# A change to a kernel

A Trainium2 kernel in raw Bass. Each change is traced through the code before it is run; then its result is given, and at the end why.

## The inputs

From the reference program:

~~~python
D_MODEL = 1024
BATCH = 1
SEQ = 512
DEPTH = 2
MLA_HEADS = 8
MLA_NOPE_DIM = 128
MLA_ROPE_DIM = 64
MLA_V_DIM = 128
MLA_Q_RANK = 384
MLA_KV_RANK = 256
ROPE_THETA = 10000.0
SWA_Q_HEADS = 16
SWA_KV_HEADS = 4
SWA_HEAD_DIM = 64
WINDOW = 128
REL_BUCKETS = 32
REL_MAX_DIST = 128
D_FF = 4 * D_MODEL
BLOCK = 128
LN_EPS = 1e-5
RMS_EPS = 1e-6
DEPTH_2 = 1
CONV_W = D_MODEL // 2
N_HEADS = 8
HEAD_DIM = (D_MODEL - CONV_W) // N_HEADS
ATTN_W = N_HEADS * HEAD_DIM
IN_COLS = 3 * CONV_W + 3 * ATTN_W
CONV_K = 3
D_FF_2 = 2816
PLE_DIM = 256
DILATED_PAIRS = ((128, 1), (512, 4), (2048, 16))
EPS = 1e-6
_drawn_inputs = setup_inputs
def setup_inputs(seed=0):
    out = dict(first_inputs(seed))
    for name, value in second_inputs(seed + 1).items():
        if name != "x":
            out[name + "_2"] = value
    return out
def setup_inputs(seed=0):
    import zlib
    import numpy as np
    out = dict(_drawn_inputs(seed))
    spreads = {}
    factors = {'mla_g_q': 8.0,
     'mla_g_kv': 8.0,
     'swa_sinks': 8.0,
     'rel_bias': 3.158,
     'conv_b_2': 8.0,
     'q_norm_g_2': 4.221,
     'k_norm_g_2': 4.064,
     'ffn_conv_b_2': 8.0,
     'g_ple_2': 21.594}
    for name, (base, spread) in spreads.items():
        noise = np.random.default_rng([zlib.crc32(name.encode()), seed]).standard_normal(out[name].shape)
        drawn = base * np.exp(spread * noise) if base else spread * noise
        out[name] = __import__('jax').numpy.asarray(drawn.astype(out[name].dtype))
    for name, factor in factors.items():
        out[name] = (out[name] * factor).astype(out[name].dtype)
    return out
~~~

## The kernel

This version passes the check below. Parts that the changes do not touch are left out, as marked.

~~~python
from contextlib import ExitStack
import numpy as np
import concourse.bass as bass
from concourse import mybir
ALU = mybir.AluOpType
ACT = mybir.ActivationFunctionType
F32 = mybir.dt.float32
F32R = mybir.dt.float32r
RSQRT = ACT.Abs_reciprocal_sqrt
P = 128
T = 512
D = 1024
KT = D // P
BANK = 512
SLAB = 2048
# ... lines 16 to 19 left out
HEAD_SCALE = 64.0 ** -0.5
# ... lines 21 to 28 left out
SWA_OUT = 53
# ... lines 30 to 50 left out
X_IN, MLA_O, LN_0, LN_1, SWA_O, LN_2, LN_3, MIX_Y, FFN_X, PLE_X = 0, 8, 16, 32, 48, 56, 72, 88, 96, 104
HALF = T // 2
PIECES = ((0, 1), (1, 2), (2, 4), (4, 6), (6, 8))
# ... lines 54 to 57 left out
def place(g):
    if g in THIRDS:
        return 2
    return (g + sum(g > n for n in THIRDS)) % 2
# ... lines 62 to 65 left out
APART = 256
# ... lines 67 to 69 left out
def half_cols(h):
    return slice(HALF * h, HALF * (h + 1))
# ... lines 72 to 79 left out
VEC = {}
# ... lines 81 to 91 left out
        first = [max(0, i - 1) if band else 0 for i in range(4)]
        self.key0 = [f * P for f in first]
        self.tiles = [list(range(first[i], i + 1)) for i in range(4)]
# ... lines 95 to 113 left out
def program(nc, slabs, x_t, ple_t, vecs, rel_bias, onehot, line_mask, rope, mats, causal, dilated, out):
    ctx = ExitStack()
    with ctx:
        def sem(name):
            return ctx.enter_context(nc.semaphore(name))
# ... lines 119 to 121 left out
        w_hi = [keep(f"w_hi{s}", [P, SLAB + APART // 4], F32R) for s in range(2)]
        w_lo = [keep(f"w_lo{s}", [P, SLAB + APART // 4], F32R) for s in range(2)]
        act_hi = keep("act_hi", [P, KT, T], F32R)
        act_lo = keep("act_lo", [P, KT, T], F32R)
# ... lines 126 to 129 left out
        tmp = keep("tmp", [P, 2, 2, T])
# ... lines 131 to 134 left out
        sum1 = keep("sum1", [P, T])
        sum2 = keep("sum2", [P, T])
        rstd = keep("rstd", [P, T])
# ... lines 138 to 147 left out
        ps = ctx.enter_context(nc.psum_tensor("ps", [P, 8, BANK], F32))
        floors = [0]
        def part(floor, *specs):
            made = []
            with ExitStack() as shared:
                if floor:
                    floors[0] += 1
                    shared.enter_context(nc.sbuf_tensor(f"floor{floors[0]}", [P, floor], F32))
# ... lines 156 to 198 left out
        gate, gconv, silu, ffh, top = part(
# ... lines 200 to 209 left out
        cast_hi, cast_lo = sem("cast_hi"), sem("cast_lo")
        slab_done = sem("slab_done")
        slab_read = sem("slab_read")
        act_ready = sem("act_ready")
        x_landed = [sem(f"x_landed{i}") for i in range(len(PIECES))]
# ... lines 215 to 218 left out
        sq_done = sem("sq_done")
        sum_ready, mean_done = sem("sum_ready"), sem("mean_done")
        half_done, half_read = sem("half_done"), sem("half_read")
# ... lines 222 to 232 left out
        line_done, line_ready, line_stored, rows_stored = (sem("line_done"), sem("line_ready"),
                                                           sem("line_stored"), sem("rows_stored"))
        strips_landed, late_strips_landed = sem("strips_landed"), sem("late_strips_landed")
        v_zeroed, u_zeroed = sem("v_zeroed"), sem("u_zeroed")
# ... lines 237 to 243 stand in the diff
        last_done, last_read = sem("last_done"), sem("last_read")
        p_split, sig_done, out_ready, stored = (sem("p_split"), sem("sig_done"),
                                                          sem("out_ready"), sem("stored"))
        class Attention:
# ... lines 248 to 266 left out
        def col(name, i=0):
            at = VEC[name] + i
# ... lines 269 to 273 left out
        def head_values(g, e):
            b = banks(g)
            return ps[:, b:b + 2, :].rearrange("p t (x e c) -> p (t x) e c", e=2, c=64)[:, :, e, :]
        assert all(slab_width(g) == SLAB for g in range(SWA_KV, FFN_A_DOWN))
        def banks(g):
            flip = MLA_OUT <= g < MLP0 or g >= MIX_OUT
            return 2 * ((g + flip) % 2)
# ... lines 281 to 283 left out
            return ap3d.rearrange("p m (h c) -> p m h c", h=2)
        def pair_bank(half, p):
            return 4 * p if half else 2 + 3 * p
        def rope_bank(n):
# ... lines 288 to 295 stand in the diff
            return (0, 1, 2, 7, 3, 4, 5, 6)[t]
        def out_banks(g):
            return 4 if g - 2 in AFTER_NORM else banks(g)
        block = ctx.enter_context(nc.Block())
        @block.sync
        def _(sp):
# ... lines 302 to 307 stand in the diff
                             (cossin[:, :, :], rope), (strip[:, :], causal)):
                sp.dma_start(dst, src).then_inc(const_landed, 16)
            with sp.Fori(1, SLABS // 2) as n:
                for s in range(2):
                    sp.wait_ge(cast_lo, n * 2 + (s - 1))
                    sp.dma_start(stage[s][:, :], slabs[bass.ds(n * 2 + s, 1)].rearrange("a p w -> p (a w)"))\
                      .then_inc(landed[s], 16)
        @block.gpsimd
        def _(pool):
            nc.gpsimd.memset(tmp[:, 0, 0, 0:3 * P], 0.0).then_inc(warm_set, 1)
# ... lines 318 to 324 left out
            pool.wait_ge(sum_ready, SUM_READY["ffn"])
            nc.gpsimd.memset(gate[:, :, 0:2], 0.0).then_inc(u_zeroed, 1)
        @block.scalar
        def _(act):
            links = [0]
            def link(ins):
                links[0] += 1
                ins.then_inc(act_link, 1)
                act.wait_ge(act_link, links[0])
            def cast(g, more=0, width=None):
                if g >= SLABS:
                    return
                s, p, w = g % 2, place(g), width or slab_width(g)
                act.wait_ge(landed[s], 16 * (g // 2 + s) + more * 8)
                if g >= 2:
                    act.wait_ge(slab_done, place_free(g) + more)
                o = first_weight(g)
                nc.scalar.activation(w_hi[p][:, o:o + w], stage[s][:, 0:w], ACT.Copy).then_inc(cast_hi, 1)
# ... lines 343 to 346 left out
            def wide_roots(name, dst, square, sums, scale):
                act.wait_ge(wide_sum, WIDE[name])
                link(nc.scalar.activation(dst, sums, RSQRT, scale=float(scale), bias=eps[:, 1:2]))
                nc.scalar.activation(square, dst, ACT.Square, scale=float((scale / 2) ** 0.5)).then_inc(wide_root, 1)
            def half_roots(n, h):
                act.wait_ge(mean_done, 2 * n + h + 1)
                nc.scalar.activation(sum1[:, half_cols(h)], ps[:, 4 + 2 * h, 0:HALF], ACT.Square).then_inc(mean_squared, 1)
                act.wait_ge(half_var, 2 * n + h + 1)
                link(nc.scalar.activation(sum2[:, half_cols(h)], stat[:, half_cols(h)], RSQRT))
                nc.scalar.activation(sum1[:, half_cols(h)], sum2[:, half_cols(h)], ACT.Square, scale=float(0.5 ** 0.5))                    .then_inc(half_root, 1)
            def rstd_copy(name, dst, bank):
                act.wait_ge(spread_done, NORM[name])
                nc.scalar.activation(dst[:, :], ps[:, bank, :], ACT.Copy).then_inc(rstd_ready, 1)
# ... lines 360 to 413 left out
            nc.scalar.activation(tmp[:, 0, 0, :], ps[:, b, :], ACT.Square).then_inc(c_read, 1)
# ... lines 415 to 420 left out
            for half in range(2):
# ... lines 422 to 447 left out
                def mla_out(u):
                    act.wait_ge(mla.mixed, u + 1)
                    nc.scalar.activation(act_hi[:, u, :], ps[:, 6 + u % 2, :], ACT.Copy).then_inc(mla.out_hi, 1)
# ... lines 451 to 460 left out
            def load_bias(u, heads, done):
                at = 2 * P * (u % 8)
                act.dma_start(strips[:, at:at + 2 * P * heads].rearrange("p (h j) -> p h j", h=heads),
# ... lines 464 to 475 stand in the diff
                def squares(h, j):
                    c = half_cols(h)
                    if h == 0:
                        act.wait_ge(half_read, 3 * n + j)
                    else:
                        act.wait_ge(slab_read, first + j + 1)
                    nc.scalar.activation(tmp[:, j % 2, :, c], y[:, 2 * j:2 * j + 2, c], ACT.Square)\
                        .then_inc(sq_done, 1)
                def apply(h, pairs):
                    c = half_cols(h)
                    for p in pairs:
                        act.wait_ge(norm_z, 8 * n + 4 * h + p + 1)
                        for t in (2 * p, 2 * p + 1):
                            ins = nc.scalar.activation(y[:, t, c], y[:, t, c], ACT.Identity, bias=col(beta, t),
                                                       scale=col(gain, t))
                        link(ins)
                        if last:
                            for t in (2 * p, 2 * p + 1):
                                ins = nc.scalar.activation(act_hi[:, t, c], y[:, t, c], ACT.Copy,
                                                           scale=col("g_mix", t))
                        else:
                            ins = nc.scalar.activation(act_hi[:, 2 * p:2 * p + 2, c], y[:, 2 * p:2 * p + 2, c],
                                                       ACT.Copy)
                        ins.then_inc(norm_hi, 1)
# ... lines 500 to 512 left out
            def mlp(first, layer):
                def up(g, j, more, done, by_half=False):
                    b = out_banks(g)
                    act.wait_ge(slab_done, g + 1 + more)
                    act.wait_ge(slab_read, g - 1 + more)
# ... lines 518 to 553 left out
            for e in range(2):
                ins = nc.scalar.activation(sv_hi[:, :, 128 * e:128 * e + 64], head_values(g + 1, e), ACT.Copy)
# ... lines 556 to 624 left out
            def qk_hi(half, p):
                g = (DIL_A, DIL_B)[half]
                dst, raw, scale = ((dq_hi, tmp[:, 0, :, :], HEAD_SCALE), (dk_hi, k_raw, 1.0))[p]
# ... lines 628 to 699 left out
            def rms_out(read, count, tiles, n, gain):
# ... lines 701 to 704 left out
                squares = p_raw if gain == "g_ffn" and n == 3 else tmp[:, n % 2, :, :]
                nc.scalar.activation(squares[:, 0:len(tiles), :], y[:, tiles[0]:tiles[-1] + 1, :],
                                     ACT.Square).then_inc(sq_done, 1)
# ... lines 708 to 729 left out
            wide_roots("ffn", sum2[:, :], rstd[:, :], ps[:, 7, :], 1.0)
            load_table(ACT.Silu)
            for rnd, (first, down, before, count) in enumerate(((FFN_A, FFN_A_DOWN, 0, FF_A),
                                                                (FFN_B, FFN_B_DOWN, FF_A, FF_B))):
# ... lines 734 to 750 stand in the diff
            load_table(RSQRT)
            for j in range(8):
                rms_out(slab_read, FFN_B_DOWN + j + 1, [j], j, "g_ple")
                cast(FFN_B_DOWN + j + 2)
            wide_roots("ple", sum2[:, :], rstd[:, :], ps[:, 7, :], 1.0)
# ... lines 756 to 776 left out
        def _(dve):
            links = [0]
            def link(ins):
                links[0] += 1
                ins.then_inc(dve_link, 1)
                dve.wait_ge(dve_link, links[0])
# ... lines 783 to 786 left out
            def cast(g, more=0, width=None):
                if g >= SLABS:
                    return
                s, p, w = g % 2, place(g), width or slab_width(g)
                dve.wait_ge(cast_hi, g + 1 + more)
                o = first_weight(g)
                split(w_lo[p][:, o:o + w], stage[s][:, 0:w], w_hi[p][:, o:o + w]).then_inc(cast_lo, 1)
            def mean_squares(name, bank, scale, width=4, at=0):
                dve.wait_ge(tok_sums, NORM[name])
                nc.vector.tensor_scalar(tok_v[:, at:at + width], ps[:, bank, at:at + width], float(scale), RMS_EPS, ALU.mult,
                                        ALU.add).then_inc(var_ready, 1)
            def invert_root(name, width=4, at=0):
# ... lines 799 to 804 left out
                nc.vector.scalar_tensor_tensor(r, q, 1.5, s, ALU.add, ALU.mult).then_inc(tok_ready, 1)
# ... lines 806 to 812 left out
            def bias(a, prob, u, table, floor=None):
                h, at = a.h, a.score_banks[u % 2]
# ... lines 815 to 817 left out
                for m, group in enumerate(h.groups):
                    dve.wait_ge(a.scored, scored_before(a, u, m) + 1)
                    for i in group:
                        bank, c = h.place[i]
# ... lines 822 to 842 left out
                    nc.vector.tensor_scalar(part, part, rden[:, n + i:n + i + 1], None, ALU.mult)\
                        .then_inc(a.normed, 1)
            def turn_lo(a, pt_hi, pt_lo, u):
                for n, w in enumerate(a.h.segments):
# ... lines 847 to 872 stand in the diff
                    return nc.vector.scalar_tensor_tensor(part, part, ALPHA, source, ALU.mult, ALU.add)
                return nc.vector.tensor_tensor(part, part, source, ALU.add)
            def add_out(g, t, more=0, scaled=False):
                b = banks(g)
                dve.wait_ge(slab_done, g + 1 + more)
                source = ps[:, 2:8:5, :] if g == SWA_OUT else ps[:, b:b + 2, :]
# ... lines 879 to 890 stand in the diff
                    if h == 0:
# ... lines 892 to 898 stand in the diff
                        dve.wait_ge(half_read, 3 * n + j)
                    else:
                        dve.wait_ge(slab_read, first + j + 1)
                    link(nc.vector.tensor_tensor(sum1[:, c], sum1[:, c], y[:, t, c], ALU.add))
                    ins = nc.vector.tensor_tensor(sum1[:, c], sum1[:, c], y[:, t + 1, c], ALU.add)
                    if j == 3:
                        ins.then_inc(sum_ready, 1)
                    else:
                        link(ins)
                    dve.wait_ge(sq_done, 7 * n + 3 * h + j + 1)
                    link(nc.vector.tensor_tensor(sum2[:, c], sum2[:, c], tmp[:, j % 2, 0, c], ALU.add))
                    ins = nc.vector.tensor_tensor(sum2[:, c], sum2[:, c], tmp[:, j % 2, 1, c], ALU.add)
                    if j == 3:
                        ins.then_inc(sum_ready, 1)
# ... lines 913 to 920 left out
                def statistics(h):
                    c, bank = half_cols(h), 5 + 2 * h
# ... lines 923 to 926 left out
                    nc.vector.tensor_scalar(v, v, 0.0, LN_EPS, ALU.max, ALU.add).then_inc(half_var, 1)
# ... lines 928 to 932 left out
                def scale(h, p):
                    c = half_cols(h)
                    nc.vector.tensor_tensor(y[:, 2 * p:2 * p + 2, c], y[:, 2 * p:2 * p + 2, c],
                                            over_tiles(rstd[:, c], 2), ALU.mult).then_inc(norm_z, 1)
                def lo(h, p):
# ... lines 938 to 943 left out
                    else:
                        pair_ = slice(2 * p, 2 * p + 2)
                        split(act_lo[:, pair_, c], y[:, pair_, c], act_hi[:, pair_, c]).then_inc(act_ready, 2)
# ... lines 947 to 952 left out
                link(centre(0, 4, 4))
                add_half(1, 1)
                scale(0, 2)
                scale(0, 3)
                lo(0, 0)
                lo(0, 1)
                cast(first + 4)
                add_half(1, 2)
                lo(0, 2)
# ... lines 962 to 969 stand in the diff
                scale(1, 0)
                scale(1, 1)
                link(centre(1, 4, 4))
                for p in range(4):
                    lo(1, p)
                    if p < 2:
                        scale(1, p + 2)
            def mlp(first, layer):
                def up(g, j, more, done, by_half=False):
# ... lines 979 to 1001 left out
            for p, (a, b) in enumerate(PIECES):
# ... lines 1003 to 1008 left out
                split(w_lo[0][:, c], stage[0][:, c], w_hi[0][:, c]).then_inc(cast_lo if last else first_lo, 1)
                dve.wait_ge(x_hi, p + 1)
                split(act_lo[:, a:b, :], y[:, a:b, :], act_hi[:, a:b, :]).then_inc(act_ready, b - a)
# ... lines 1012 to 1037 left out
            nc.vector.tensor_copy(mark[:, :], sum1[:, 0:1]).then_inc(c_split, 1)
# ... lines 1039 to 1041 left out
            nc.vector.tensor_tensor(sum1[:, :], sum1[:, :], tmp[:, 1, 0, :], ALU.add).then_inc(sum_ready, 1)
            nc.vector.tensor_copy(sum2[:, :], tmp[:, 1, 1, :]).then_inc(slab_read, 1)
            cast(3)
            link(wide_step("mla_q", stat[:, :], sum1[:, :], ps[:, 4, :], D / Q_RANK))
            dve.wait_ge(c_read, 4)
            nc.vector.tensor_copy(negmax[:, 1:2], sum1[:, 0:1]).then_inc(slab_read, 1)
# ... lines 1048 to 1050 left out
            c_scale(2)
            c_low(1)
            c_low(2)
            dve.wait_ge(slab_read, 1)
# ... lines 1055 to 1066 stand in the diff
            for half in range(2):
                g = MLA_HALF + 4 * half
                for p in range(2):
                    n = 6 * half + p
                    b = pair_bank(half, p)
                    dve.wait_ge(proj_hi, n + 1)
                    split_scaled(act_lo[:, 4 + 2 * p:6 + 2 * p, :], ps[:, b:b + 2, :], MLA_SCALE,
                                 act_hi[:, 4 + 2 * p:6 + 2 * p, :]).then_inc(slab_read, 1)
# ... lines 1075 to 1082 left out
                for p, hi, lo in ((2, kn_hi, kn_lo), (3, mv_hi, mv_lo)):
                    for q in range(2):
# ... lines 1085 to 1087 left out
                        ins = split(lo[:, 2 * q:2 * q + 2, :], ps[:, b:b + 2, :], hi[:, 2 * q:2 * q + 2, :])
                    ins.then_inc(slab_read, 1)
# ... lines 1090 to 1094 left out
                def mla_out(u):
                    dve.wait_ge(mla.out_hi, u + 1)
                    split(act_lo[:, u, :], ps[:, 6 + u % 2, :], act_hi[:, u, :]).then_inc(act_ready, 1)
# ... lines 1098 to 1112 left out
            split(halves(swa_k_lo[:, :, :]), by_halves(banks(g)), halves(swa_k_hi[:, :, :])).then_inc(slab_read, 1)
            cast(g + 3)
            dve.wait_ge(proj_hi, 12 + 2)
            for e in range(2):
                c = slice(128 * e, 128 * e + 64)
                ins = split(sv_lo[:, :, c], head_values(g + 1, e), sv_hi[:, :, c])
# ... lines 1119 to 1121 left out
            for m in range(2):
                ins = split_scaled(sq_lo[:, m, :].rearrange("p (h c) -> p h c", h=2),
# ... lines 1124 to 1177 left out
            for p in range(4):
                dve.wait_ge(sq_done, SQUARED["mix"] + p + 1)
                if p == 0:
                    ins = nc.vector.tensor_tensor(sum2[:, :], tmp[:, 0, 0, :], tmp[:, 0, 1, :], ALU.add)
                else:
                    link(nc.vector.tensor_tensor(sum2[:, :], sum2[:, :], tmp[:, p % 2, 0, :], ALU.add))
                    ins = nc.vector.tensor_tensor(sum2[:, :], sum2[:, :], tmp[:, p % 2, 1, :], ALU.add)
# ... lines 1185 to 1220 left out
            def conv_tile(j):
# ... lines 1222 to 1226 left out
                dst, by = ((zc[:, k, :], rstd2[:, :]), (u_pad[:, k, 2:T + 2], zc[:, k, :]),
                           (yc[:, 2 + k, :], rstd[:, :]))[j // 2]
                ins = nc.vector.tensor_tensor(dst, ps[:, 7, :], by, ALU.mult)
# ... lines 1230 to 1247 left out
            def qk_lo(half, p):
                hi, lo, raw, scale = ((dq_hi, dq_lo, tmp[:, 0, :, :], HEAD_SCALE), (dk_hi, dk_lo, k_raw, 1.0))[p]
# ... lines 1250 to 1264 left out
            def dil_out(u):
# ... lines 1266 to 1270 left out
                if u % 2:
                    if t:
                        ins = nc.vector.tensor_tensor(sum2[:, :], sum2[:, :], stat[:, :], ALU.add)
                    else:
                        dve.wait_ge(tok_ready, NORM["mix"])
                        ins = nc.vector.tensor_copy(sum2[:, :], stat[:, :])
# ... lines 1277 to 1330 left out
            dve.wait_ge(sq_done, SQUARED["dil"] + 5)
            link(nc.vector.tensor_tensor(sum1[:, :], sum1[:, :], tmp[:, 1, 0, :], ALU.add))
            nc.vector.tensor_tensor(sum1[:, :], sum1[:, :], tmp[:, 1, 1, :], ALU.add).then_inc(sum_ready, 1)
            wide_step("conv", rstd2[:, :], sum1[:, :], ps[:, 7, :], 2.0).then_inc(rstd_ready, 1)
# ... lines 1335 to 1361 left out
            for u in range(4, 8):
# ... lines 1363 to 1373 left out
                elif u == 6:
                    cast(MIX_ATT + 1)
            dil_out(7)
            def rms_out(tiles, n, gain, squared):
                for k, t in enumerate(tiles):
                    dve.wait_ge(mix_hi, n_hi[0] + 1)
                    n_hi[0] += 1
                    split_scaled(act_lo[:, t, :], y[:, t, :], col(gain, t), act_hi[:, t, :])\
# ... lines 1382 to 1388 stand in the diff
            split(p_lo[:, :, :], p_raw[:, :, :], p_hi[:, :, :]).then_inc(p_split, 1)
            dve.wait_ge(rstd_ready, RSTD["attn"])
            def att_out(j):
                g = MIX_ATT + j // 2
# ... lines 1393 to 1398 left out
                if j == 1:
                    nc.vector.tensor_tensor(mix_part[:, 0, :], ps[:, att_bank(2), :], stat[:, :], ALU.mult)
                    link(nc.vector.tensor_tensor(mix_part[:, 1, :], ps[:, att_bank(3), :], stat[:, :], ALU.mult))
# ... lines 1402 to 1404 left out
                nc.vector.tensor_tensor(y[:, 2 * j:2 * j + 2, :], y[:, 2 * j:2 * j + 2, :], mix_part[:, :, :],
                                        ALU.add).then_inc(slab_read if j % 2 else part_read, 1)
# ... lines 1407 to 1419 left out
            wide_step("ffn", rstd[:, :], sum2[:, :], ps[:, 7, :], 1.0).then_inc(rstd_ready, 1)
            cast(FFN_A + 2)
            dve.wait_ge(rstd_ready, RSTD["ffn"])
            dve.wait_ge(u_zeroed, 2)
            for rnd, (first, down, before, count) in enumerate(((FFN_A, FFN_A_DOWN, 0, FF_A),
                                                                (FFN_B, FFN_B_DOWN, FF_A, FF_B))):
# ... lines 1426 to 1448 stand in the diff
                    for b in range(2):
                        gated(b, 0, slice(b, b + 1), lambda name, k: col(name, k * 22 + b))
                        if b:
                            cast(first + b + 2)
                with dve.Fori(1 if rnd == 0 else 0, count // 2) as i:
                    for b in range(2):
                        gated(b, i * 2, bass.ds(i * 2 + b, 1),
                              lambda name, k: vec[:, bass.ds(i * 2 + (VEC[name] + k * 22 + before + b), 1)])
                        cast(first + b + 2, i * 2, SLAB)
                for j in range(8):
                    g = down + j
                    dve.wait_ge(slab_done, g + 1)
                    nc.vector.tensor_tensor(y[:, j, :], y[:, j, :], ps[:, banks(g), :], ALU.add)\
# ... lines 1462 to 1465 left out
            wide_step("ple", rstd[:, :], sum2[:, :], ps[:, 7, :], 1.0).then_inc(rstd_ready, 1)
            dve.wait_ge(rstd_ready, RSTD["ple"])
            for j in range(3):
# ... lines 1469 to 1477 left out
                nc.vector.tensor_tensor(y[:, 2 * j:2 * j + 2, :], y[:, 2 * j:2 * j + 2, :],
                                        gate_in[:, j % 2, :, :], ALU.add).then_inc(out_ready, 1)
            for n, (m, c) in enumerate(LAST_PARTS):
# ... lines 1481 to 1486 left out
                nc.vector.tensor_tensor(y[:, 6 + m, c], y[:, 6 + m, c], part, ALU.add).then_inc(out_ready, 1)
        @block.tensor
        def _(pe):
            def product(out, l_hi, l_lo, r_hi, r_lo, start, stop, shared=False):
                mm = nc.tensor.matmul
                mm(out, l_lo, r_hi, start=start, stop=False, skip_group_check=shared)
                mm(out, l_hi, r_hi, start=False, stop=False, skip_group_check=shared)
                return mm(out, l_hi, r_lo, start=False, stop=stop, skip_group_check=shared)
            def gemm(g, outs, kt, hi, lo, ready=None, more=0, free=None, at=0):
# ... lines 1496 to 1498 left out
                if free > 0:
                    pe.wait_ge(slab_read, free + more)
                if g:
                    pe.wait_ge(cast_lo, g + 1 + more)
                for k in range(kt):
                    if ready:
                        ready(k)
                    for m, o in enumerate(outs):
                        c = (k * len(outs) + m) * P
                        last = product(o, w_hi[s][:, c:c + P], w_lo[s][:, c:c + P], hi[:, at + k, :],
                                       lo[:, at + k, :], k == 0, k == kt - 1)
                last.then_inc(slab_done, 1)
            def plain(g, kt=KT, hi=act_hi, lo=act_lo, ready=None, more=0, n=2, free=None):
                b = out_banks(g)
                gemm(g, [ps[:, b + m, :] for m in range(n)], kt, hi, lo, ready, more, free)
# ... lines 1514 to 1520 stand in the diff
                        ready(k)
                    for m in range(2):
                        w = first_weight(g) + (k * 2 + m) * P
                        last = product(ps[:, bank, HALF * m:HALF * (m + 1)], w_hi[s][:, w:w + P],
                                       w_lo[s][:, w:w + P], hi[:, k, c], lo[:, k, c], k == 0 and m == 0,
                                       k == KT - 1, True)
                return last
            def values(g, ready=None, tiles=range(4)):
                s, w, o = place(g), 2 * P, first_weight(g)
                pe.wait_ge(slab_read, g - 1)
                pe.wait_ge(cast_lo, g + 1)
                for i in tiles:
# ... lines 1533 to 1555 left out
            def between(steps, then=None):
                def ready(k):
                    if k in steps:
                        steps[k]()
                    if then:
                        then(k)
                return ready
            def score(a, u, operands, first):
                h, at = a.h, a.score_banks[u % 2]
                for m, group in enumerate(h.groups):
# ... lines 1566 to 1569 left out
                    for i in group:
                        bank, c = h.place[i]
                        dst = ps[:, at + bank, c:c + h.width[i]]
                        parts = operands(u, i, slice(h.key0[i], h.key0[i] + h.width[i]))
# ... lines 1574 to 1576 left out
            def score_pair(u, operands):
                h = swa.h
                for m, group in enumerate(h.groups):
                    for i in group:
                        bank, c = h.place[i]
                        outs = [ps[:, swa.score_banks[w % 2] + bank, c:c + h.width[i]] for w in (u, u + 1)]
                        parts = [operands(w, i, slice(h.key0[i], h.key0[i] + h.width[i]))[0] for w in (u, u + 1)]
# ... lines 1584 to 1643 left out
            def mla_score(u, first):
# ... lines 1645 to 1647 left out
                h, at = mla.h, mla.score_banks[u % 2]
                for own, ((q_hi, q_lo, tile, rows), (k_hi, k_lo)) in zip((True, False), kinds):
                    for m, group in enumerate(h.groups):
# ... lines 1651 to 1653 left out
                        for i in group:
                            bank, c = h.place[i]
                            w, q, dst = h.width[i], slice(i * P, (i + 1) * P), ps[:, at + bank, c:c + h.width[i]]
# ... lines 1657 to 1671 left out
            def c_tiles(at):
                return lambda k: pe.wait_ge(c_ready, at + k + 1)
            for half in range(2):
                g = MLA_HALF + 4 * half
                n = 1 + 2 * half
                if half:
                    pe.wait_ge(mla.biased, 16)
                    steps = {1: lambda: mla_turn(3), 2: lambda: mla_mix(3)}
                else:
                    pe.wait_ge(c_read, 4)
                    pe.wait_ge(c_full, 3)
                    steps = {1: sums_kv}
# ... lines 1684 to 1698 left out
                pe.wait_ge(cast_lo, g + 4)
# ... lines 1700 to 1719 left out
            def half_stats(n, h):
                for x, (src, bank, done) in enumerate(((sum1, 4 + 2 * h, mean_done), (sum2, 5 + 2 * h, half_squares))):
                    pe.wait_ge(sum_ready, SUM_READY["ln"] + 4 * n + 2 * h + x + 1)
                    nc.tensor.matmul(ps[:, bank, 0:HALF], ones, src[:, half_cols(h)], start=True, stop=True)\
                        .then_inc(done, 1)
# ... lines 1725 to 1732 stand in the diff
                half_gemm(g + 1, 1, hi, lo).then_inc(slab_done, 1)
                pe.wait_ge(slab_read, g + 1)
                half_gemm(g + 2, 1, hi, lo).then_inc(slab_done, 1)
            def norm_tiles(gen, h):
                def ready(k):
                    if k % 2 == 0:
                        pe.wait_ge(act_ready, gen + 8 * h + k + 2)
                return ready
            def after_norm(g, n, gen, late=None, last=None):
                pe.wait_ge(half_read, 3 * n + 3)
                half_gemm(g, 0, act_hi, act_lo, norm_tiles(gen, 0))
                half_gemm(g + 1, 0, act_hi, act_lo, between({4: lambda: half_stats(n, 1)}))
                half_gemm(g + 2, 0, act_hi, act_lo)
                pe.wait_ge(slab_read, g)
                half_gemm(g, 1, act_hi, act_lo, norm_tiles(gen, 1)).then_inc(slab_done, 1)
                half_gemm(g + 1, 1, act_hi, act_lo, late).then_inc(slab_done, 1)
                half_gemm(g + 2, 1, act_hi, act_lo, last).then_inc(slab_done, 1)
            def mlp(first, n, gen):
                def hidden(g, more):
                    return lambda k: pe.wait_ge(slab_read, g + k // 2 + 1 + more)
# ... lines 1753 to 1805 left out
            def q_steps(j, steps):
                g, m = SWA_Q + 1 + j // 2, j % 2
                if 0 in steps:
                    if j >= 2:
                        q_free(j - 1)
                    pe.wait_ge(cast_lo, g + 1)
# ... lines 1812 to 1814 left out
            def out_steps(m, steps):
                return tile_steps(SWA_OUT, m, 7 if m else 2, steps, o_hi, o_lo, act_tiles(SWA_O))
            g = SWA_KV
            pe.wait_ge(half_read, 3 * 1 + 3)
# ... lines 1819 to 1821 left out
            half_gemm(g, 1, act_hi, act_lo, norm_tiles(LN_1, 1)).then_inc(slab_done, 1)
            values(g + 1, None, (2, 3))
            half_gemm(g + 2, 1, act_hi, act_lo).then_inc(slab_done, 1)
# ... lines 1825 to 1830 left out
            for p in range(8):
# ... lines 1832 to 1839 left out
                if p == 0:
                    q_steps(1, range(3, 6))
                elif p <= 4:
                    q_steps(p + 1, range(3))
# ... lines 1844 to 1850 stand in the diff
                if p == 0:
                    q_steps(1, range(6, 8))
# ... lines 1853 to 1859 stand in the diff
                swa_mix(2 * p)
                swa_mix(2 * p + 1)
                spread_sums(p)
# ... lines 1863 to 1869 stand in the diff
            def last_heads():
                out_steps(1, (7,))
                out_steps(0, (7,)).then_inc(slab_done, 1)
            before_norm(SWA_OUT + 1, 2, o_hi, o_lo, between({7: last_heads}))
            mlp(MLP1, 2, LN_2)
            def mix_sums():
                pe.wait_ge(mix_sq, 4)
                token_sums(sum2, 6).then_inc(tok_sums, 1)
            after_norm(CONV, 3, LN_3, between({6: mix_sums}),
                       between({2: lambda: spread("mix", 6).then_inc(spread_done, 1)}))
            def dil_operands(u, i, keys):
                p, q, r = (u // 2) % 2, slice(i * P, (i + 1) * P), 64 * (u % 2)
# ... lines 1882 to 1908 left out
            def conv_sums():
                pe.wait_ge(sum_ready, SUM_READY["conv"])
                feature_sum(sum1, 7).then_inc(wide_sum, 1)
# ... lines 1912 to 2001 left out
            pe.wait_ge(cast_lo, MIX_ATT + 1)
# ... lines 2003 to 2008 left out
            feature_sum(sum2, 6).then_inc(wide_sum, 1)
# ... lines 2010 to 2012 left out
            pe.wait_ge(cast_lo, MIX_ATT + 2)
# ... lines 2014 to 2016 left out
            s = place(PLE_PROJ)
            pe.wait_ge(cast_lo, PLE_PROJ + 1)
            pe.wait_ge(p_split, 2)
            for n, (t, m) in enumerate(PROJ_PARTS):
# ... lines 2021 to 2024 left out
                for x in range(t, t + m):
                    for k in range(2):
                        c = (k * KT + x) * P
# ... lines 2028 to 2044 stand in the diff
                    plain(down + j, kt=count, hi=h_hi, lo=h_lo, ready=hidden if j == 0 else None, n=1)
            for j in range(3):
                plain(PLE_GATE + j, ready=act_tiles(PLE_X) if j == 0 else None)
                if j == 0:
                    pe.wait_ge(sum_ready, SUM_READY["ple"])
                    feature_sum(sum2, 7).then_inc(wide_sum, 1)
            s, g = place(PLE_GATE + 3), PLE_GATE + 3
            pe.wait_ge(slab_read, g - 1)
            pe.wait_ge(cast_lo, g + 1)
            for n, (m, c) in enumerate(LAST_PARTS):
                for k in range(KT):
# ... lines 2056 to 2131 left out
    for before, count in ((0, FF_A), (FF_A, FF_B)):
# ... lines 2133 to 2143 left out
def pack_vectors(a):
    def tiles(v):
        return v.reshape(-1, P).T
    parts = {"g_q": tiles(a["mla_g_q"][0]), "g_kv": tiles(a["mla_g_kv"][0]), "g_mix": tiles(a["g_mix_2"][0]),
             "conv_w": tiles(a["conv_w_2"][0]), "conv_b": tiles(a["conv_b_2"][0]),
             "qn_g": tiles(np.tile(a["q_norm_g_2"][0], 2)), "kn_g": tiles(np.tile(a["k_norm_g_2"][0], 2)),
# ... lines 2150 to 2158 left out
    for name, part in parts.items():
# ... lines 2160 to 2187 left out
~~~

## The check

Each version is built for the chip and then run in the instruction-level simulator with its race detector on. The run must end, and the outputs must be finite and agree with the reference within bounds. A version can fail by a data race, a semaphore race, a deadlock, NaN or inf, wrong values, a read of memory that it has not written, or a refusal by the build. The simulator fills memory that was never written with NaN and refuses most reads of bytes that still belong to an earlier tile.

## Change 1, to the kernel above

~~~diff
--- before.py
+++ after.py
@@ -237,7 +237,8 @@
         qk_sq, qk_full = sem("qk_sq"), sem("qk_full")
         dil_ready = sem("dil_ready")
         mix_sq, mix_hi = sem("mix_sq"), sem("mix_hi")
-        conv_done, silu_done, ffh_done, ffh_hi = sem("conv_done"), sem("silu_done"), sem("ffh_done"), sem("ffh_hi")
+        conv_done, silu_done, ffh_hi = sem("conv_done"), sem("silu_done"), sem("ffh_hi")
+        gate_done = sem("gate_done")
         ff_step, h_ready = sem("ff_step"), sem("h_ready")
         proj_done, proj_read = sem("proj_done"), sem("proj_read")
         part_done, part_read = sem("part_done"), sem("part_read")
@@ -288,8 +289,10 @@
             return (1, 4, 7, 3, 7)[n]
         def q_bank(j):
             return 7 if j else 6
-        def half_banks(b, h):
-            return ps[:, b + h, :].rearrange("p (m c) -> p m c", m=2)
+        def half_bank(g, h):
+            return out_banks(g) + (1 - h if g == SWA_OUT + 2 else h)
+        def half_banks(g, h):
+            return ps[:, half_bank(g, h), :].rearrange("p (m c) -> p m c", m=2)
         def last_bank(n):
             return (banks(PLE_GATE + 3), banks(PLE_GATE + 3) + 1, 4)[n]
         def att_bank(t):
@@ -302,6 +305,7 @@
             for i, (a, b) in enumerate(PIECES):
                 c = slice(2 * P * a, 2 * P * b)
                 sp.dma_start(stage[0][:, c], slabs[0][:, c]).then_inc(first_landed[i], 16)
+            sp.wait_ge(x_landed[3], 16)
             sp.dma_start(stage[1][:, :], slabs[1]).then_inc(landed[1], 16)
             for dst, src in ((stat[0:32, 0:16], rel_bias), (sum2[0:32, 0:LINE], onehot),
                              (sum1[0:16, 0:LINE], line_mask), (vec[:, :], vecs), (mat[:, :, :], mats),
@@ -464,12 +468,9 @@
                               bass.AP(bias_rows.tensor, u * P * LINE + P - 1,
                                       [[LINE - 1, P], [P * LINE, heads], [1, 2 * P]])).then_inc(done, 16)
             def layer_norm(first, n, gain, beta, last=False):
-                if first == SWA_OUT:
-                    cast(first + 3)
+                cast(first + 3 if first == SWA_OUT else first + 2)
                 act.wait_ge(slab_read, first + 1)
                 nc.scalar.activation(tmp[:, 0, :, :], y[:, 0:2, :], ACT.Square).then_inc(sq_done, 1)
-                if first != SWA_OUT:
-                    cast(first + 2)
                 load_table(RSQRT)
                 if first != SWA_OUT:
                     cast(first + 3)
@@ -734,17 +735,17 @@
                 def gated(b, more, tile):
                     act.wait_ge(conv_done, 6 + before + b + 1 + more)
                     nc.scalar.activation(silu[:, b, :], gconv[:, b, :], ACT.Silu).then_inc(silu_done, 1)
-                    act.wait_ge(ffh_done, before + b + 1 + more)
+                    act.wait_ge(slab_read, first + b + 1 + more)
                     nc.scalar.activation(h_hi[:, tile, :], ffh[:, b:b + 1, :], ACT.Copy).then_inc(ffh_hi, 1)
                 if rnd == 0:
                     for b in range(2):
+                        gated(b, 0, slice(b, b + 1))
                         if b:
                             cast(first + b + 2)
-                        gated(b, 0, slice(b, b + 1))
                 with act.Fori(1 if rnd == 0 else 0, count // 2) as i:
                     for b in range(2):
+                        gated(b, i * 2, bass.ds(i * 2 + b, 1))
                         cast(first + b + 2, i * 2, SLAB)
-                        gated(b, i * 2, bass.ds(i * 2 + b, 1))
                 if rnd == 0:
                     for j in range(8):
                         cast(down + j + 2)
@@ -847,26 +848,22 @@
                     dve.wait_ge(a.turn_hi, a.nseg * u + n + 1)
                     split(pt_lo[:, BANK * n:BANK * n + w], ps[:, a.trans_bank + n, 0:w],
                           pt_hi[:, BANK * n:BANK * n + w]).then_inc(a.turn_lo, 1)
-            def sums(tiles, squares, squared, first, last, with_mean):
-                for dst, parts, wait in ((sum1, [y[:, t, :] for t in tiles], False), (sum2, squares, True)):
-                    if dst is sum1 and not with_mean:
-                        continue
-                    if wait:
-                        dve.wait_ge(sq_done, squared)
-                    if first and len(parts) == 2:
-                        ins = nc.vector.tensor_tensor(dst[:, :], parts[0], parts[1], ALU.add)
-                        parts = []
-                    elif first:
-                        ins = nc.vector.tensor_copy(dst[:, :], parts[0])
-                        parts = []
-                    for k, part in enumerate(parts):
-                        ins = nc.vector.tensor_tensor(dst[:, :], dst[:, :], part, ALU.add)
-                        if k < len(parts) - 1:
-                            link(ins)
-                    if last:
-                        ins.then_inc(sum_ready, 1)
-                    else:
+            def sums(squares, squared, first, last):
+                dve.wait_ge(sq_done, squared)
+                if first and len(squares) == 2:
+                    ins = nc.vector.tensor_tensor(sum2[:, :], squares[0], squares[1], ALU.add)
+                    squares = []
+                elif first:
+                    ins = nc.vector.tensor_copy(sum2[:, :], squares[0])
+                    squares = []
+                for k, part in enumerate(squares):
+                    ins = nc.vector.tensor_tensor(sum2[:, :], sum2[:, :], part, ALU.add)
+                    if k < len(squares) - 1:
                         link(ins)
+                if last:
+                    ins.then_inc(sum_ready, 1)
+                else:
+                    link(ins)
             def add(t, c, source, scaled):
                 part = y[:, t:t + 2, c]
                 if scaled:
@@ -879,12 +876,12 @@
                 add(t, slice(0, T), source, scaled).then_inc(slab_read, 1)
             def layer_norm(first, n, scaled=False, last=False):
                 add_out(first, 0, scaled=scaled)
-                if first == SWA_OUT:
-                    cast(first + 3)
                 dve.wait_ge(slab_read, first + 1)
-                sums([0, 1], [tmp[:, 0, k, :] for k in range(2)], 7 * n + 1, True, False, True)
+                link(nc.vector.tensor_tensor(sum1[:, :], y[:, 0, :], y[:, 1, :], ALU.add))
+                cast(first + 3 if first == SWA_OUT else first + 2)
+                dve.wait_ge(sq_done, 7 * n + 1)
+                link(nc.vector.tensor_tensor(sum2[:, :], tmp[:, 0, 0, :], tmp[:, 0, 1, :], ALU.add))
                 if first != SWA_OUT:
-                    cast(first + 2)
                     cast(first + 3)
                 def add_half(h, j):
                     g, c = first + j, half_cols(h)
@@ -892,7 +889,7 @@
                         dve.wait_ge(half_done, 3 * n + j)
                     else:
                         dve.wait_ge(slab_done, g + 1)
-                    add(2 * j, c, half_banks(banks(g), h), scaled).then_inc(slab_read if h else half_read, 1)
+                    add(2 * j, c, half_banks(g, h), scaled).then_inc(slab_read if h else half_read, 1)
                 def half_sums(h, j):
                     c, t = half_cols(h), 2 * j
                     if h == 0:
@@ -962,8 +959,8 @@
                 half_sums(1, 1)
                 lo(0, 3)
                 cast(first + 5)
+                add_half(1, 3)
                 half_sums(1, 2)
-                add_half(1, 3)
                 half_sums(1, 3)
                 cast(first + 6)
                 statistics(1)
@@ -1055,12 +1052,12 @@
             dve.wait_ge(c_read, 5)
             nc.vector.tensor_tensor(sum2[:, :], sum2[:, :], tmp[:, 0, 0, :], ALU.add).then_inc(sum_ready, 1)
             rope_cosine(0)
+            cast(4)
             link(wide_step("mla_kv", tmp[:, 0, 1, :], sum2[:, :], ps[:, 0, :], D / KV_RANK))
             dve.wait_ge(c_read, 6)
             nc.vector.tensor_copy(negmax[:, 0:1], sum1[:, 0:1]).then_inc(slab_read, 1)
             c_scale(3)
             c_scale(4)
-            cast(4)
             rope_sine(0)
             c_low(3)
             c_low(4)
@@ -1382,7 +1379,7 @@
                         .then_inc(act_ready, 1)
                 last = tiles[-1] == KT - 1
                 squares = p_raw if gain == "g_ffn" and n == 3 else tmp[:, n % 2, :, :]
-                sums(tiles, [squares[:, k, :] for k in range(len(tiles))], squared + n + 1, n == 0, last, False)
+                sums([squares[:, k, :] for k in range(len(tiles))], squared + n + 1, n == 0, last)
             n_hi = [4]
             wide_step("attn", stat[:, :], sum2[:, :], ps[:, 6, :], 2.0).then_inc(rstd_ready, 1)
             dve.wait_ge(p_split, 1)
@@ -1426,23 +1423,24 @@
                 def gated(b, more, tile, tap):
                     at = before + b
                     bank = banks(first + b)
-                    dve.wait_ge(slab_done, first + b + 1 + more)
+                    dve.wait_ge(gate_done, at + 1 + more)
                     nc.vector.tensor_tensor(gate[:, b, 2:T + 2], ps[:, bank, :], rstd[:, :], ALU.mult)\
                         .then_inc(ff_step, 1)
-                    nc.vector.tensor_tensor(ffh[:, b, :], ps[:, bank + 1, :], rstd[:, :], ALU.mult)\
-                        .then_inc(slab_read, 1)
-                    dve.wait_ge(ff_step, 3 * at + 1 + more * 3)
+                    dve.wait_ge(ff_step, 4 * at + 1 + more * 4)
                     nc.vector.tensor_scalar(gconv[:, b, :], gate[:, b, 2:T + 2], tap("fconv_w", 2),
                                             tap("fconv_b", 0), ALU.mult, ALU.add).then_inc(ff_step, 1)
-                    dve.wait_ge(ff_step, 3 * at + 2 + more * 3)
+                    dve.wait_ge(ff_step, 4 * at + 2 + more * 4)
                     nc.vector.scalar_tensor_tensor(gconv[:, b, :], gate[:, b, 1:T + 1], tap("fconv_w", 1),
                                                    gconv[:, b, :], ALU.mult, ALU.add).then_inc(ff_step, 1)
-                    dve.wait_ge(ff_step, 3 * at + 3 + more * 3)
+                    dve.wait_ge(ff_step, 4 * at + 3 + more * 4)
                     nc.vector.scalar_tensor_tensor(gconv[:, b, :], gate[:, b, 0:T], tap("fconv_w", 0),
                                                    gconv[:, b, :], ALU.mult, ALU.add).then_inc(conv_done, 1)
                     dve.wait_ge(silu_done, at + 1 + more)
-                    nc.vector.tensor_tensor(ffh[:, b, :], ffh[:, b, :], silu[:, b, :], ALU.mult)\
-                        .then_inc(ffh_done, 1)
+                    nc.vector.tensor_tensor(silu[:, b, :], silu[:, b, :], rstd[:, :], ALU.mult).then_inc(ff_step, 1)
+                    dve.wait_ge(ff_step, 4 * at + 4 + more * 4)
+                    dve.wait_ge(slab_done, first + b + 1 + more)
+                    nc.vector.tensor_tensor(ffh[:, b, :], ps[:, bank + 1, :], silu[:, b, :], ALU.mult)\
+                        .then_inc(slab_read, 1)
                     dve.wait_ge(ffh_hi, at + 1 + more)
                     split(h_lo[:, tile, :], ffh[:, b:b + 1, :], h_hi[:, tile, :]).then_inc(h_ready, 1)
                 if rnd == 0:
@@ -1514,7 +1512,7 @@
             def act_tiles(gen):
                 return lambda k: pe.wait_ge(act_ready, gen + k + 1)
             def half_gemm(g, h, hi, lo, ready=None):
-                s, bank, c = place(g), out_banks(g) + h, half_cols(h)
+                s, bank, c = place(g), half_bank(g, h), half_cols(h)
                 pe.wait_ge(cast_lo, g + 1)
                 for k in range(KT):
                     if ready:
@@ -1725,8 +1723,10 @@
             def before_norm(g, n, hi, lo, ready=None):
                 pe.wait_ge(slab_read, g - 1)
                 half_gemm(g, 0, hi, lo, ready).then_inc(half_done, 1)
+                if g != SWA_OUT + 1:
+                    pe.wait_ge(slab_read, g)
+                half_gemm(g + 1, 0, hi, lo).then_inc(half_done, 1)
                 pe.wait_ge(slab_read, g)
-                half_gemm(g + 1, 0, hi, lo).then_inc(half_done, 1)
                 pe.wait_ge(half_read, 3 * n + 1)
                 half_gemm(g + 2, 0, hi, lo).then_inc(half_done, 1)
                 half_gemm(g, 1, hi, lo, between({5: lambda: half_stats(n, 0)})).then_inc(slab_done, 1)
@@ -1844,7 +1844,9 @@
                 elif p == 5:
                     q_free(5)
                     pe.wait_ge(cast_lo, SWA_OUT + 1)
-                    out_steps(1, range(3))
+                    out_steps(1, range(2))
+                elif p == 6:
+                    out_steps(1, (4,))
                 elif p == 7:
                     out_steps(0, range(3, 6))
                 turn(swa, 2 * p + 1, s_prob)
@@ -1853,7 +1855,7 @@
                 elif p <= 4:
                     q_steps(p + 1, range(3, 6))
                 elif p <= 6:
-                    out_steps(1, (3,) if p == 5 else (5,))
+                    out_steps(1, (2,) if p == 5 else (5,))
                 else:
                     out_steps(1, (6,))
                     out_steps(0, (6,))
@@ -1863,7 +1865,7 @@
                 if 1 <= p <= 4:
                     q_steps(p + 1, range(6, 8))
                 elif p == 5:
-                    out_steps(1, (4,))
+                    out_steps(1, (3,))
                 elif p == 6:
                     pe.wait_ge(swa.biased, 64)
                     out_steps(0, range(3))
@@ -2028,17 +2030,30 @@
                         last = product(ps[:, att_bank(x), :], w_hi[s][:, c:c + P], w_lo[s][:, c:c + P],
                                        p_hi[:, k, :], p_lo[:, k, :], k == 0, k == 1)
                 last.then_inc(proj_done if n < 4 else slab_done, 1)
+            def gate_slab(g, more=0, ready=None):
+                s, b = place(g), out_banks(g)
+                pe.wait_ge(slab_read, g - 1 + more)
+                pe.wait_ge(cast_lo, g + 1 + more)
+                steps = [(k, m) for m in range(2) for k in range(KT)]
+                for k, m in sorted(steps) if ready else steps:
+                    if ready and m == 0:
+                        ready(k)
+                    c = (k * 2 + m) * P
+                    last = product(ps[:, b + m, :], w_hi[s][:, c:c + P], w_lo[s][:, c:c + P], act_hi[:, k, :],
+                                   act_lo[:, k, :], k == 0, k == KT - 1)
+                    if k == KT - 1:
+                        last.then_inc(slab_done if m else gate_done, 1)
             for rnd, (first, down, before, count) in enumerate(((FFN_A, FFN_A_DOWN, 0, FF_A),
                                                                 (FFN_B, FFN_B_DOWN, FF_A, FF_B))):
                 if rnd == 0:
                     pe.wait_ge(proj_read, 4)
-                    plain(first, ready=act_tiles(FFN_X))
+                    gate_slab(first, ready=act_tiles(FFN_X))
                     pe.wait_ge(sum_ready, SUM_READY["ffn"])
                     feature_sum(sum2, 7).then_inc(wide_sum, 1)
-                    plain(first + 1)
+                    gate_slab(first + 1)
                 with pe.Fori(1 if rnd == 0 else 0, count // 2) as i:
                     for b in range(2):
-                        plain(first + b, more=i * 2)
+                        gate_slab(first + b, i * 2)
                 for j in range(8):
                     def hidden(k):
                         pe.wait_ge(h_ready, before + k + 1)
~~~

### Trace

1. Hunks in order.
   - `ffh_done` is dropped and `gate_done` added.
   - `half_bank` swaps the two halves' banks for `SWA_OUT + 2`.
   - SP waits on `x_landed[3]` before loading slab 1.
   - ACT `layer_norm`: the first cast moves before the Square.
   - ACT `gated`: waits on `slab_read`, and runs before the cast.
   - DVE `sums` is reduced to `sum2`; `layer_norm` opens with its own sums; `half_banks` takes `g`; `add_half(1, 3)` precedes `half_sums(1, 2)`.
   - DVE `cast(4)` moves before the mla_kv `wide_step`.
   - DVE `gated`: four `ff_step` per tile, `silu` scaled in place, `ffh` read late from PSUM.
   - PE: `half_gemm` bank, a `slab_read` wait moved in `before_norm`, `out_steps` spread differently, new `gate_slab`.

2. SP. Does the wait close a cycle? SP's printed lines before it are only the five slab-0 pieces, so x is loaded from another queue, in lines left out. Nothing printed makes those loads depend on slab 1. The wait is on the whole 16 of one piece, which is the count the Trainium skill's DMA page asks for. No printed cycle.

3. `half_bank`. With `SWA_OUT = 53`, `banks(54) = 0`, `banks(55) = 2`, `banks(56) = 0` (no flip between MLP0 and MIX_OUT). Slab 53 lies in banks 2 and 7, as `ps[:, 2:8:5, :]` and `7 if m else 2` show. New slab 55: h=0 in bank 3, h=1 in bank 2. Writer and reader both use `half_bank(g, h)`. DVE formerly used `banks(g)` where it now has `out_banks(g)`; PE always wrote through `out_banks`, so the two had to coincide for these slabs.

4. Is bank 3 free when PE writes it without `slab_read >= 54`? Slab 53 does not occupy it. The remaining users would be SWA scores, transposes and mixes. The first `half_gemm(54, 0, ...)` runs `last_heads` at k=7, whose `out_steps(1, (7,))` uses `act_tiles(SWA_O)` and therefore needs output tile 7 split by DVE. That output depends on the last scores, transposes, mixes and their PSUM reads. `pe.wait_ge(swa.biased, 64)` also came at p=6. Bank 3 is free.

5. The rest of that sequence: `slab_read >= 54` now precedes `half_gemm(56, 0)` (bank 0, guarded by `half_read >= 3n+1`). Slab 54 h=1 goes to bank 1, slab 55 h=1 to bank 2 (slab 53 has been read), slab 56 h=1 to bank 1 after `slab_read >= 55`. DVE adds 55 h=0 at `half_done >= 3n+1`, the second increment, so the counts hold. For other norms `slab_read >= g` still comes before the second half. Closed.

6. `layer_norm` openings. DVE: `add_out` gives `slab_read` = first+1, `sum1` is linked, then cast, then `sq_done >= 7n+1`, then `sum2`. ACT: cast, wait `slab_read`, Square. DVE's cast needs only `cast_hi`, and ACT's cast comes before its Square, so neither waits on the other backwards. ACT's cast(first+2) needs a free weight place; its former user is slab first or earlier, which completes without anything from this norm. `place_free` itself is left out. No cycle is printed.

7. `add_half(1, 3)` earlier. Its `slab_read` increment, first+4, releases ACT's `squares(1, 3)`, which writes `tmp[:, 1, :, c]`. Could DVE still be reading that buffer? The former reader is `half_sums(1, 1)`, which remains before it and ends in a `link`. `half_sums(1, 2)` reads `tmp[:, 0]`, the other buffer. The add touches y tiles 6 and 7, while `squares(1, 2)` reads 4 and 5. PE needs `slab_read >= first+2` for the last half, supplied by `add_half(1, 1)`. Safe, and no wait on `half_sums(1, 2)`.

8. `sums`. The remaining printed caller passes squares, count, first, last; the removed branch was the with-mean one. Both rewritten opening sums are linked. Equivalent.

9. DVE `cast(4)`. It needs `cast_hi >= 5` before the kv `wide_step`. ACT's order there is left out. Could PE need kv statistics before freeing a weight place? `c_low(1)` and `c_low(2)` are already issued, and the q half has 384/128 = 3 tiles, so its gemm needs no kv tile; `sums_kv` needs the `sum_ready` emitted just before. The printed lines form no cycle; the unseen ACT order is a residual risk.

10. DVE `gated`, at=0: gate write raises `ff_step` to 1, wait 1; gconv to 2, wait 2; second tap to 3, wait 3; third raises `conv_done`; silu scaling to 4, wait 4. at=1: 5, 6, 7, 8, waits 4·1+1.. match. A tile with `more` = 2 adds 8. In round B `before = FF_A` continues the count. All fit.

11. Buffers. ACT overwrites `silu[:, b]` two tiles later, after a later `conv_done`; before that DVE waited `ffh_hi`, which ACT raises after `slab_read`, raised by the instruction that read `silu`. `ffh` has a RAW wait by `slab_read >= first+b+1+more`, and the DVE split, issued before later tiles, reads it after `ffh_hi`. The value is ps·(silu·rstd), the old product reassociated. One PSUM input per instruction is legal on Vector.

12. `gate_slab`. Gate bank b finishes at (k=7, m=0) and raises `gate_done`; then bank b+1 is written while DVE reads b, and different banks do not collide by the Trainium skill's PSUM page. With `ready`, sorted steps interleave (k, m), and DVE reading b while (7,1) writes b+1 is again separate. Each bank has its own start at k=0. Reuse waits `slab_read >= g-1`, raised at the `ffh` read, after the gate read completed by `ff_step`. The gate read waits `gate_done >= at+1+more`: 1, 2, then 3 at i=1, b=0. Matches one increment per slab.

13. ACT loop order. Round A: FFN_A+2 is cast beforehand, gated(0), gated(1), cast +3, then i=1: gated for slab +2, cast +4, gated for +3, cast +5. Each slab is cast before its gated trip, and DVE has the same order. Round B starts at i=0 with FFN_B and +1 cast by j=6, 7 of the down loop; its last trip casts the first two down slabs. No cycle.

14. `out_steps(1, ...)`: p=5 does 0,1 / 2 / 3; p=6 does 4 / 5; p=7 does 6; `last_heads` does 7. Each k once and in order in bank 7, no earlier relative to its tile than before. Start and stop remain at the ends.

15. The riskiest new access is PE writing bank 3 ahead of `slab_read >= 54`; `last_heads` at k=7 with `act_tiles(SWA_O)` closes it. The unseen ACT position around `cast(4)` is what could still bring a deadlock. No fault was found, so the forecast is that the check is passed.

Verdict before the run: it passes the check (chance of passing: 82 in 100).

### Result

The version failed with a data race.

~~~text
PsumBankConflict: PSUM bank conflict (core 0): PE WRITE(ps) and the earlier DVE READ(ps) both use PSUM bank 2, partitions 0-31, and nothing orders them: the earlier instruction is DVE instruction #680 and engine PE is only synchronized with DVE instructions through #679.
Prior Instruction I-2996 : DVE TensorScalarPtr wait:S[slab_done]>=56 out=[dt.float32@y_set+2304:[[4096, 128], [512, 2], [1, 256]]] in=[dt.float32@y_set+2304:[[4096, 128], [512, 2], [1, 256]], 1.4142135623730951, dt.float32@ps_set+1024:[[4096, 128], [1, 512]]] op0=AluOpType.mult reverse0=False op1=AluOpType.add reverse1=False apply_transpose=False is_tensor_scalar_addr=False is_scalar_tensor_tensor=True is_tensor_tensor_scan=False negate_second_output=False  update:S[slab_read]++1
Current Instruction I-8711 :  PE Matmult wait:S[act_ready]>=58 out=[dt.float32@ps_set+1024:[[4096, 128], [1, 256]]] in=[dt.float32r@act_hi_set:[[4096, 128], [1, 256]], dt.float32r@w_lo0_set+16:[[2112, 128], [1, 128]]] start_tensor_calc=True stop_tensor_calc=False tile_size=(128, 128) tile_position=(0, 0) 
~~~

## Trying a fix

The message names a bank 2 overlap after SWA_OUT. The DVE read waits `slab_done` >= 56 and touches columns from 256 of y tiles 4 and 5: it is `add_half(1, 2)`, slab 55. The PE write waits `act_ready` >= 58 = LN_2 + 2, so it opens the first `half_gemm(g, 0, ...)` of the next `after_norm`, likely slab 57, for which `banks` gives 2. Its `half_read` >= 3n+3 = 9 covers only h=0 reads. Formerly slab 55 used bank 2 for h=0; the new `half_bank` puts h=1 there, read later, after `lo(0, 0)` and `lo(0, 1)`. The wait on `slab_read` >= g comes only before h=1. A repair can order PE behind that read, whose increment makes `slab_read` 54 + 2 = 56. A wait before `mlp(MLP1, 2, LN_2)` keeps the swap and spares the other norms.

~~~diff
--- before.py
+++ after.py
@@ -1874,4 +1874,5 @@
                 out_steps(0, (7,)).then_inc(slab_done, 1)
             before_norm(SWA_OUT + 1, 2, o_hi, o_lo, between({7: last_heads}))
+            pe.wait_ge(slab_read, SWA_OUT + 3)
             mlp(MLP1, 2, LN_2)
             def mix_sums():
~~~

PE now passes only after `add_half(1, 2)` has read bank 2. No cycle is expected: that add needs `slab_done` >= 56, already issued in `before_norm`, and it follows DVE's `cast(first + 4)`, whose `cast_lo` the slab 57 matmuls needed anyway. Bank 3 then holds slab 55's h=0, covered by `half_read`. The remaining risk is a later fault hidden so far, in `gate_slab` or DVE `gated`, whose printed counts fit. Chance of passing: 83 in 100.

The patched version passed the check.

The run confirms that a wait for `slab_read` >= 56 before `mlp(MLP1, 2, LN_2)` orders the two accesses; the patched version was not run on a chip. This cures the fault and keeps the bank swap. It gives up the overlap of slab 57's first matmuls with `add_half(1, 2)`. That `mlp` opens with `after_norm` for slab 57 is inferred, since those lines and the value of `MLP1` are left out; the message itself shows the write to bank 2 and its wait for `act_ready` >= 58.

## Why change 1 failed

The rule is that the next writer of a PSUM bank and quadrant must be ordered after the last read of it by another engine; a wait that counts only earlier reads does not give that order. Before the change, slab 55's left half lay in bank 2, so `half_read` >= 9 counted its read. Its right half lay in bank 3, which slab 57 writes only after `slab_read` >= 57. On a chip PE could overwrite unread sums, or collide: the Trainium skill's PSUM page reports `PSUM_COLLISION` and wrong data (not run).

The trace in hindsight. Steps 4 and 5 checked the swapped banks only against what came before. Step 5 stopped at slab 56, and "Closed" assumed that slab 55's bank 2 had no further user until slab 55 had been read. Step 5 also misstated a count: `add_half(0, 2)` adds slab 55's left half at `half_done` >= 3n + 2, which is the second increment, not at 3n + 1; the counts still hold.

No step visited `after_norm`, whose left half starts with `pe.wait_ge(half_read, 3 * n + 3)` and has `pe.wait_ge(slab_read, g)` only after three left-half gemms. Carrying the bank table of step 3 on to `banks(57)` = 2·(57 % 2) = 2 would have shown the next writer.

Step 15 named bank 3 as the riskiest access; it was the side that held. The risk raised in step 9 for `cast(4)` is not a fault: the patched version keeps that order.

To carry over. When data moves to another PSUM bank, check the next writer of each bank too: it must be ordered after the read of what is now stored there, here through `slab_read`, because `half_read` no longer covers that read.
